# A change to a kernel

A Trainium2 kernel in raw Bass for eight cores. Each change is traced through the code before it is run; then its result is given, and at the end why.

## The inputs

From the reference program:

~~~python
D_MODEL = 1024
BATCH = 8
SEQ = 2048
DEPTH = 2
W_POOL = D_MODEL // 2
W_SSM = D_MODEL // 2
W_LRU = D_MODEL // 2
W_GMLP = D_MODEL // 2
N_BRANCH = 4
W_BRANCH = D_MODEL // 2
POOL_WINDOWS = (2, 4, 8, 16)
POOL_GROUPS = 4
POOL_GC = W_POOL // POOL_GROUPS
SSM_H = 16
SSM_G = W_SSM // SSM_H
SSM_P = 64
SSM_DT_MIN = 1e-3
SSM_DT_MAX = 1e-1
LRU_BLOCKS = 8
LRU_BC = W_LRU // LRU_BLOCKS
LRU_C = 8.0
CONV_W = 4
GMLP_CHUNK = 128
GMLP_GROUPS = 4
GMLP_GC = W_GMLP // GMLP_GROUPS
D_FF = 4 * D_MODEL
D_IN = W_POOL + W_SSM + 2 * W_LRU + 2 * W_GMLP
SPLITS = (W_POOL, W_POOL + W_SSM, W_POOL + W_SSM + W_LRU, W_POOL + W_SSM + 2 * W_LRU)
EPS = 1e-6
def setup_inputs(seed: int = 0) -> dict:
    key = jax.random.key(seed)
    it = iter(jax.random.split(key, 48))
    nk = lambda: next(it)
    f32 = jnp.float32
    def nrm(shape, scale):
        return jax.random.normal(nk(), shape, f32) * scale
    def gain(shape):
        return 1.0 + 0.05 * jax.random.normal(nk(), shape, f32)
    Dp = DEPTH
    n_idx = jnp.arange(SSM_P, dtype=f32)
    lam_re = -0.5 + 0.01 * jax.random.normal(nk(), (Dp, 2, SSM_G, SSM_P), f32)
    lam_im = jnp.pi * n_idx + 0.01 * jax.random.normal(nk(), (Dp, 2, SSM_G, SSM_P), f32)
    log_dt = jax.random.uniform(nk(), (Dp, 2, SSM_G), f32, np.log(SSM_DT_MIN), np.log(SSM_DT_MAX))
    a0 = jax.random.uniform(nk(), (Dp, 2, W_LRU), f32, 0.9, 0.999)
    s0 = a0 ** (1.0 / LRU_C)
    lru_lam = jnp.log(s0) - jnp.log1p(-s0)
    return {
        'x': nrm((BATCH, SEQ, D_MODEL), 1.0),
        'c': nrm((BATCH, D_MODEL), 1.0),
        'ada_w': nrm((Dp, D_MODEL, 6 * D_MODEL), 0.5 * D_MODEL ** -0.5),
        'ada_b': nrm((Dp, 6 * D_MODEL), 0.02),
        'norm1_g': gain((Dp, D_MODEL)),
        'w_in': nrm((Dp, D_MODEL, D_IN), D_MODEL ** -0.5),
        'pool_w': nrm((Dp, POOL_GROUPS, POOL_GC, POOL_GC), POOL_GC ** -0.5),
        'pool_scale': gain((Dp, W_POOL)),
        'ssm_lam_re': lam_re,
        'ssm_lam_im': lam_im,
        'ssm_log_dt': log_dt,
        'ssm_b_re': nrm((Dp, SSM_G, SSM_P, SSM_H), (2 * SSM_H) ** -0.5),
        'ssm_b_im': nrm((Dp, SSM_G, SSM_P, SSM_H), (2 * SSM_H) ** -0.5),
        'ssm_c_re': nrm((Dp, 2, SSM_G, SSM_H, SSM_P), (2 * SSM_P) ** -0.5),
        'ssm_c_im': nrm((Dp, 2, SSM_G, SSM_H, SSM_P), (2 * SSM_P) ** -0.5),
        'ssm_d': nrm((Dp, W_SSM), 0.5),
        'ssm_glu_w': nrm((Dp, W_SSM, W_SSM), W_SSM ** -0.5),
        'ssm_glu_b': nrm((Dp, W_SSM), 0.02),
        'lru_conv_w': nrm((Dp, CONV_W, W_LRU), CONV_W ** -0.5),
        'lru_conv_b': nrm((Dp, W_LRU), 0.02),
        'lru_wa': nrm((Dp, 2, LRU_BLOCKS, LRU_BC, LRU_BC), LRU_BC ** -0.5),
        'lru_ba': nrm((Dp, 2, W_LRU), 0.02),
        'lru_wx': nrm((Dp, 2, LRU_BLOCKS, LRU_BC, LRU_BC), LRU_BC ** -0.5),
        'lru_bx': nrm((Dp, 2, W_LRU), 0.02),
        'lru_lam': lru_lam,
        'gmlp_norm_g': gain((Dp, W_GMLP)),
        'gmlp_ws': nrm((Dp, GMLP_GROUPS, GMLP_CHUNK, GMLP_CHUNK), 0.5 * GMLP_CHUNK ** -0.5),
        'gmlp_bs': gain((Dp, GMLP_GROUPS, GMLP_CHUNK)),
        'w_branch': nrm((Dp, N_BRANCH, W_BRANCH, D_MODEL), W_BRANCH ** -0.5),
        'w_gate': nrm((Dp, D_MODEL, N_BRANCH * D_MODEL), D_MODEL ** -0.5),
        'b_gate': nrm((Dp, N_BRANCH * D_MODEL), 0.02),
        'w_out': nrm((Dp, D_MODEL, D_MODEL), D_MODEL ** -0.5),
        'norm2_g': gain((Dp, D_MODEL)),
        'w_ff1': nrm((Dp, D_MODEL, D_FF), D_MODEL ** -0.5),
        'w_ff2': nrm((Dp, D_FF, D_MODEL), D_FF ** -0.5),
        'final_g': gain((D_MODEL,)),
    }
~~~

## The kernel

This version passes the check below. Parts that the changes do not touch are left out, as marked.

~~~python
import itertools
import numpy as np
from contextlib import ExitStack
import concourse.bass as bass
import concourse.mybir as mybir
from concourse.bass_utils import run_bass_kernel_spmd
F32 = mybir.dt.float32
BF16 = mybir.dt.bfloat16
I32 = mybir.dt.int32
AF = mybir.ActivationFunctionType
ALU = mybir.AluOpType
L = 2048
# ... lines 13 to 23 left out
        self.sem = stack.enter_context(nc.semaphore(name))
# ... lines 25 to 29 left out
    def mark(self, *event):
        self.count += self.step
        self.counted[(self.name,) + event] = self.count
        return self.step
# ... lines 34 to 39 left out
    def wait_ge(self, flag, *event):
        value = flag.at(*event)
        if value > self.passed.get(flag.name, 0):
            self.e.wait_ge(flag.sem, value)
            self.passed[flag.name] = value
class Arena:
# ... lines 46 to 48 left out
        self.top = 0
        self.marks = []
        self.peak = 0
    def f32(self, cols):
        a = self.ap[:, self.top:self.top + cols]
        self.top += cols
        self.peak = max(self.peak, self.top)
        assert self.top <= self.words, f"arena overflow {self.top} > {self.words}"
        return a
    def bf16(self, cols):
        return self.f32((cols + 1) // 2).bitcast(BF16)[:, :cols]
    def push(self):
        self.marks.append(self.top)
    def pop(self):
        self.top = self.marks.pop()
def weights_in(nc):
# ... lines 65 to 71 stand in the diff
            pv=dram_in(f"pv{l}", [PVROWS, 128]),
            adaw=dram_in(f"adaw{l}", [D, 6 * D]),
            win=dram_in(f"win{l}", [D, 3072]),
            poolw=dram_in(f"poolw{l}", [4, 128, 128]),
            ssc=dram_in(f"ssc{l}", [128, 3 * 64]),
            ssb=dram_in(f"ssb{l}", [128, 2 * 32 * 16]),
            sscc=dram_in(f"sscc{l}", [128, 2 * 64 * 16]),
            ssd=dram_in(f"ssd{l}", [128, 32]),
            gluw=dram_in(f"gluw{l}", [512, 512]),
            lrubd=dram_in(f"lrubd{l}", [128, 16 * 128]),
            gng=dram_in(f"gng{l}", [128, 512]),
            gws=dram_in(f"gws{l}", [128, 4 * 128]),
            gbs=dram_in(f"gbs{l}", [1, 512]),
# ... lines 85 to 94 left out
def plan_sbuf(A):
    B = Bufs()
    B.ident = A.f32(128)
    B.onesb = A.bf16(128)
    B.pcol = [A.f32(PVROWS) for _ in range(DEPTH)]
    B.modt = [A.f32(48) for _ in range(DEPTH)]
    B.modA = [A.f32(16) for _ in range(DEPTH)]
    B.cond = A.f32(8)
    B.epsc = A.f32(1)
    B.halfpi = A.f32(1)
    B.onec = A.f32(1)
    B.magicc = A.f32(1)
    B.signs = A.f32(2)
# ... lines 108 to 113 stand in the diff
    B.xT = A.f32(8 * L).rearrange("p (c t) -> p c t", c=8)
    top = A.top
    fixed = top + 16384
# ... lines 117 to 120 left out
    B.awq = [A.f32(8 * 256).rearrange("p (k n) -> p k n", k=8) for _ in range(3)]
    B.mrow = [A.f32(256) for _ in range(2)]
    front = A.top
    B.awq += [A.f32(8 * 256).rearrange("p (k n) -> p k n", k=8) for _ in range(2)]
    B.pvt = [A.f32(256).rearrange("p (a b) -> p a b", a=2) for _ in range(DEPTH)]
    B.cbt = A.f32(128)
    B.xtok = [A.f32(D) for _ in range(3)]
    assert A.top <= fixed
    A.top = front
    B.zt = A.bf16(4 * L).rearrange("p (c i k) -> p c i k", c=4, i=8)
    B.s_rms = Bufs()
    rms_bufs(B.s_rms)
    A.top = fixed - 2048
    B.wss = A.bf16(8 * 512).rearrange("p (k n) -> p k n", k=8)
    A.top = fixed
    B.prm = A.f32(1664)
    B.pr, B.pi = [B.prm[:, i * 576:(i + 1) * 576].rearrange("p (n t) -> p n t", n=64) for i in range(2)]
    B.fre, B.fim, B.phi8, B.rho8 = [B.prm[:, 1152 + i * 64:1216 + i * 64] for i in range(4)]
    B.iot = B.prm[:, 1408:1664]
    B.ssb = A.f32(256).rearrange("p (v g h) -> p v g h", v=2, g=8)
    B.scc = A.f32(512).rearrange("p (v d g h) -> p v d g h", v=2, d=2, g=8)
    B.c1b = A.bf16(256).rearrange("p (d g h) -> p d g h", d=2, g=8)
    B.ssd = A.f32(32)
    B.dm = A.f32(128).rearrange("p (g h) -> p g h", g=8)
    B.bb = [A.f32(256).rearrange("p (d g h) -> p d g h", d=2, g=8) for _ in range(2)]
    B.bx = A.bf16(16 * 240).rearrange("p (d g m) -> p d g m", d=2, g=8)
    scr = A.top
    B.tv = [A.f32(1024) for _ in range(2)]
    B.BTo = A.bf16(16 * 192).rearrange("p (n m) -> p n m", n=16)
    B.Cst = [A.bf16(16 * 128).rearrange("p (n m) -> p n m", n=16) for _ in range(2)]
    B.kst = [A.bf16(128).rearrange("p (g h) -> p g h", g=8) for _ in range(2)]
    prep_end = A.top
    B.angs = [B.BTo.rearrange("p n m -> p (n m)")[:, i * 1024:(i + 1) * 1024] for i in range(2)]
    A.top = scr
    B.ssc = A.f32(192).rearrange("p (i n) -> p i n", i=3)
    B.par = [A.f32(64) for _ in range(6)]
    B.pw = [A.f32(576).rearrange("p (n t) -> p n t", n=64) for _ in range(4)]
    B.iot_i = A.f32(256)
    assert A.top <= prep_end
    A.top = prep_end
# ... lines 161 to 171 stand in the diff
    B.BT = [A.bf16(16 * 192).rearrange("p (n m) -> p n m", n=16) for _ in range(2)]
    B.Ca = [A.bf16(16 * 128).rearrange("p (n m) -> p n m", n=16) for _ in range(2)]
    B.Cb = [A.bf16(16 * 128).rearrange("p (n m) -> p n m", n=16) for _ in range(2)]
    B.Ml = A.bf16(32 * 128).rearrange("p (g m) -> p g m", g=32)
    B.rho = A.f32(64)
    B.cosT = [A.bf16(1024) for _ in range(2)]
    B.sinT = [A.bf16(1024) for _ in range(2)]
    B.xa = [A.bf16(1024) for _ in range(2)]
    B.xs = [A.bf16(1024) for _ in range(2)]
    B.yast = [A.bf16(512), A.bf16(512)]
    assert A.top <= top, (A.top, top)
# ... lines 183 to 202 stand in the diff
    A.top = top
    B.zrp = A.f32(L + 4)
    B.xc = A.f32(L)
    B.xcb = A.bf16(L)
    B.rr, B.ii, B.a2, B.hsum = [A.f32(L) for _ in range(4)]
    B.ycst = A.bf16(L)
    B.cl, B.cl2, B.lt1, B.lt2 = A.f32(8), A.f32(8), A.f32(8), A.f32(8)
    B.yk = A.bf16(4 * L).rearrange("p (c t) -> p c t", c=4)
    B.sgt = [A.f32(512), A.f32(512)]
    B.mtmp = [A.f32(512), A.f32(512)]
    B.wgb = [A.bf16(8 * 128).rearrange("p (k n) -> p k n", k=8) for _ in range(3)]
    B.wbb = [A.bf16(4 * 128).rearrange("p (k n) -> p k n", k=4) for _ in range(3)]
    B.wlr = [A.bf16(8 * 256).rearrange("p (k n) -> p k n", k=8) for _ in range(2)]
    B.lbd = A.bf16(16 * 128).rearrange("p (i c) -> p i c", i=16)
    A.top = top
    B.mrg = A.bf16(8 * L).rearrange("p (c t) -> p c t", c=8)
    B.xin = [A.f32(L) for _ in range(2)]
    B.wob = [A.bf16(8 * 128).rearrange("p (k n) -> p k n", k=8) for _ in range(2)]
    A.top = h_top
    B.h2 = A.bf16(8 * 1024).rearrange("p (c t) -> p c t", c=8)
    B.w1b = [A.bf16(8 * 512).rearrange("p (k n) -> p k n", k=8) for _ in range(2)]
    A.top = top
    B.w2b = [A.bf16(16 * 128).rearrange("p (k n) -> p k n", k=16) for _ in range(3)]
    B.f1 = A.bf16(16 * 1024).rearrange("p (c t) -> p c t", c=16)
    B.fsq = [A.f32(512), A.f32(512)]
    A.top += 512
    B.f_rms = Bufs()
    rms_bufs(B.f_rms)
    assert A.top == fixed
    A.top = top
    B.osq = A.bf16(8 * 512).rearrange("p (c t) -> p c t", c=8)
    B.ort = A.f32(512)
    B.yn = A.f32(8 * 512).rearrange("p (c t) -> p c t", c=8)
    B.otok = [A.f32(D), A.f32(D)]
    return B
def emit_program(table):
    nc = bass.Bass("TRN2", target_bir_lowering=False)
    x_d, cb_d, pm_d, Wd = weights_in(nc)
    out_d = nc.dram_tensor("out", [L, D], F32, kind="ExternalOutput").ap()
    zs_d = nc.dram_tensor("zsscr", [32, 16, 8, 256], BF16, kind="Internal").ap()
    yg_d = nc.dram_tensor("ygscr", [32, 16, 8, 256], BF16, kind="Internal").ap()
# ... lines 244 to 251 left out
    with ExitStack() as st:
        AW = 53000
        arena_t = st.enter_context(nc.sbuf_tensor("arena", [128, AW], F32))
        A = Arena(arena_t[:], AW)
        banks = [st.enter_context(nc.psum_tensor(f"ps{i}", [128, 512], F32))[:] for i in range(8)]
        block = st.enter_context(nc.Block())
        B = plan_sbuf(A)
# ... lines 259 to 281 left out
        w_po, w_pm, w_pw, w_gm, w_gl, w_gs, w_gb, w_bd = [flag(n, 16) for n in ("w_po", "w_pm", "w_pw", "w_gm", "w_gl", "w_gs", "w_gb", "w_bd")]
# ... lines 283 to 285 left out
        p_act = flag("p_act")
        p_dve = flag("p_dve")
# ... lines 288 to 327 left out
        yg_out = [flag(f"yg_out{i}", 16) for i in range(2)]
        yg_in = flag("yg_in", 16)
# ... lines 330 to 362 left out
            for other in joined:
                if other != who:
                    P.wait_ge(joined[other], stage)
# ... lines 366 to 380 stand in the diff
        def pe_rms(P, l, which, tt, R):
            P.wait_ge(r_sq, l, which, tt)
            if tt >= 1:
                P.wait_ge(r_rt, l, which, tt - 1)
            for c in range(8):
                mm = P.e.matmul(banks[0], lhsT=B.onesb, rhs=R.sq[:, c, :], start=c == 0, stop=c == 7)
            mm.then_inc(r_sum.sem, r_sum.mark(l, which, tt))
        def pe_mod(P, l, n):
            nb = 5 if l == 0 else 3
            if n < 24:
# ... lines 391 to 393 left out
                for kc in range(8):
                    mm = P.e.matmul(banks[6][0:1, 0:256], lhsT=B.cond[:, kc:kc + 1], rhs=B.awq[n % nb][:, kc, :], start=kc == 0, stop=kc == 7)
                mm.then_inc(mod_mm.sem, mod_mm.mark(l, n))
            if n > 0:
                P.wait_ge(mod_ev, l, n - 1)
                for c in range(2):
                    k = (n - 1) * 2 + c
                    mm = P.e.matmul(banks[5][:, k:k + 1], lhsT=B.mrow[(n - 1) % 2][0:1, c * 128:(c + 1) * 128], rhs=B.onec[0:1, 0:1], start=True, stop=True)
                mm.then_inc(mod_tr.sem, mod_tr.mark(l, n - 1))
        def pe_prep(P, l, q, s):
            pe = P.e
            pb = (banks[1], banks[7])
            for i in range(2 * (s - 3), 2 * (s - 2)) if 3 <= s <= 6 else []:
# ... lines 407 to 413 left out
                for h in range(2):
                    d, g = (i * 2 + h) // 8, (i * 2 + h) % 8
                    blk0 = 0 if d == 0 else 7
                    mm = pe.matmul(pb[i % 2][:, h * 192:(h + 1) * 192], lhsT=B.bx[:, d, g, blk0 * 16:blk0 * 16 + 128], rhs=B.ident3, start=True, stop=True)
                mm.then_inc(a_btm.sem, a_btm.mark(l, q, i))
            if s == 6:
                P.wait_ge(a_c1, l, q)
                P.wait_ge(a_bt, l, q, 6)
                for g in range(8):
                    pe.matmul(pb[0][:, g * 32:g * 32 + 16], lhsT=B.bx[:, 0, g, 0:128], rhs=B.c1b[:, 0, g, :], start=True, stop=False)
                    pe.matmul(pb[0][:, g * 32:g * 32 + 16], lhsT=B.bx[:, 1, g, 0:128], rhs=B.c1b[:, 1, g, :], start=False, stop=True)
                    mm = pe.matmul(pb[0][0:112, g * 32 + 16:g * 32 + 32], lhsT=B.bx[:, 1, g, 128:240], rhs=B.c1b[:, 1, g, :], start=True, stop=True)
                mm.then_inc(a_km.sem, a_km.mark(l, q))
        def pe_front(P, l):
            pe = P.e
            def zs_tile(tt):
                P.wait_ge(w_in, l, "wss")
                P.wait_ge(h_ok, l, 0, tt)
                for j in range(4):
                    i = tt * 4 + j
                    if i >= 3:
                        P.wait_ge(p_act if i % 2 == 1 else p_dve, l, "zs", i - 3)
                    for kc in range(8):
                        mm = pe.matmul(banks[2 + i % 3], lhsT=B.wss[:, kc, j * 128:(j + 1) * 128], rhs=B.hT[:, kc, tt * 512:(tt + 1) * 512], start=kc == 0, stop=kc == 7)
                    mm.then_inc(p_mm.sem, p_mm.mark(l, "zs", i))
# ... lines 439 to 450 left out
        def pe_mix(P, l):
            for k in range(18):
                if k > 0 and k < 16:
# ... lines 454 to 460 stand in the diff
        def pe_fill(P, l, kind, n):
            pe = P.e
            bank = fill_bank(kind, n)
            no = fill_no[kind, n]
            if no >= 2:
                P.wait_ge(p_dve if fill_of[no - 2][0] == "sv" else p_act, l, *fill_of[no - 2])
            if kind == "utok":
                P.wait_ge(w_po, l)
                for kc in range(8):
                    mm = pe.matmul(bank, lhsT=B.hT[:, kc, n * 128:(n + 1) * 128], rhs=B.wpo[:, kc, :], start=kc == 0, stop=kc == 7)
            elif kind == "gv":
                P.wait_ge(w_gm, l)
                for kc in range(8):
                    mm = pe.matmul(bank, lhsT=B.hT[:, kc, n * 128:(n + 1) * 128], rhs=B.wgm[:, kc, 512:1024], start=kc == 0, stop=kc == 7)
            elif kind == "gu":
                P.wait_ge(w_gm, l)
                j, tt = n % 4, n // 4
                for kc in range(8):
                    mm = pe.matmul(bank, lhsT=B.wgm[:, kc, j * 128:(j + 1) * 128], rhs=B.hT[:, kc, tt * 512:(tt + 1) * 512], start=kc == 0, stop=kc == 7)
            elif kind == "sv":
# ... lines 481 to 499 stand in the diff
                P.wait_ge(p_act, l, "po", n)
                mm = pe.matmul(bank, lhsT=B.pwb[:, g, :], rhs=B.pooled[n % 2], start=True, stop=True)
            mm.then_inc(p_mm.sem, p_mm.mark(l, kind, n))
        def pe_state(P, l, u):
# ... lines 504 to 509 left out
            for v in range(2):
                for g in range(4):
                    g8 = (B4 % 2) * 4 + g
                    mm = pe.matmul(banks[v * 2 + g // 2][:, (g % 2) * 256:(g % 2 + 1) * 256], lhsT=B.BT[q % 2][:, d * 8 + g8, v * 64:v * 64 + 128], rhs=B.U[q % 2][:, g8, :], start=True, stop=True)
                mm.then_inc(s_x.sem, s_x.mark(l, u) if v == 1 else s_x.mark(l, u, "X"))
        def pe_output(P, l, b):
# ... lines 516 to 522 left out
            for g in range(4):
# ... lines 524 to 526 left out
                for d in range(2):
                    pe.matmul(dst, lhsT=B.Ca[q % 2][:, d * 8 + g8], rhs=B.Pp[d][0][:, g, 1:257], start=False, stop=False)
                    mm = pe.matmul(dst, lhsT=B.Cb[q % 2][:, d * 8 + g8], rhs=B.Pp[d][1][:, g, 1:257], start=False, stop=d == 1)
                mm.then_inc(s_y.sem, s_y.mark(l, b) if g == 3 else s_y.mark(l, b, g))
        def pe_glu(P, l):
            pe = P.e
# ... lines 533 to 543 stand in the diff
            w, tt = t // 4, t % 4
            P.wait_ge(wg_in[w % 3], l, w)
            if t >= 2:
                P.wait_ge(m_sig, l, t - 2)
            for kc in range(8):
                mm = pe.matmul(banks[4 + t % 2], lhsT=B.wgb[w % 3][:, kc, :], rhs=B.hT[:, kc, tt * 512:(tt + 1) * 512], start=kc == 0, stop=kc == 7)
            mm.then_inc(m_mm.sem, m_mm.mark(l, "gate", t))
# ... lines 551 to 553 left out
            for kc in range(4):
                mm = pe.matmul(banks[6 + t % 2], lhsT=B.wbb[w % 3][:, kc, :], rhs=B.yk[:, kc, tt * 512:(tt + 1) * 512], start=kc == 0, stop=kc == 3)
            mm.then_inc(m_mm.sem, m_mm.mark(l, "proj", t))
        def pe_lru_in(P, l, j, part):
            P.wait_ge(w_lr[j % 2], l, j)
            for tt in range(4):
# ... lines 560 to 563 left out
                for kc in range(8):
                    mm = P.e.matmul(banks[tt], lhsT=B.wlr[j % 2][:, kc, part * 128:(part + 1) * 128], rhs=B.hT[:, kc, tt * 512:(tt + 1) * 512], start=kc == 0, stop=kc == 7)
                mm.then_inc(u_mm.sem, u_mm.mark(l, "zr" if part == 0 else "zg", j, tt))
# ... lines 567 to 575 left out
        def pe_merge(P, l):
# ... lines 577 to 595 left out
            for do in range(8):
                P.wait_ge(wo_in[do % 2], l, do)
                for tt in range(4):
# ... lines 599 to 601 left out
                    for kc in range(8):
                        P.wait_ge(m_mrg, l, kc, tt)
                        mm = pe.matmul(banks[i % 4], lhsT=B.wob[do % 2][:, kc, :], rhs=B.mrg[:, kc, tt * 512:(tt + 1) * 512], start=kc == 0, stop=kc == 7)
                    mm.then_inc(m_mm.sem, m_mm.mark(l, "out", i))
        def pe_program(pe):
# ... lines 607 to 615 left out
            for i in range(25):
                pe_mod(P, 0, i)
                if i < 16:
                    P.wait_ge(x_in[i % 3], i)
                    for cg in range(2):
                        bank = banks[(0, 2, 3, 4)[(i * 2 + cg) % 4]]
# ... lines 622 to 632 left out
            for l in range(DEPTH):
# ... lines 634 to 643 left out
                for p in range(4):
                    hf = p // 2
                    for fc in range(16):
                        fi = p * 4 + fc // 4
                        P.wait_ge(w1_in[fi % 2], l, fi)
                        for t2 in range(2):
# ... lines 650 to 653 left out
                            for kc in range(8):
                                mm = pe.matmul(banks[2 + g % 3], lhsT=B.w1b[fi % 2][:, kc, fc % 4 * 128:(fc % 4 + 1) * 128], rhs=B.h2[:, kc, t2 * 512:(t2 + 1) * 512], start=kc == 0, stop=kc == 7)
# ... lines 656 to 674 left out
            for tt in range(4):
# ... lines 676 to 680 left out
                for n4 in range(4):
                    n = tt * 4 + n4
                    for cg in range(2):
                        bank = banks[2 + (n * 2 + cg) % 4]
# ... lines 685 to 767 left out
        def act_mix(P, l):
# ... lines 769 to 781 left out
            def gelu_out(b):
                if b >= 2:
                    P.wait_ge(yg_out[b % 2], l, b - 2)
                for h in range(2):
                    P.wait_ge(s_y, l, b, 1) if h == 0 else P.wait_ge(s_y, l, b)
                    ev = act.activation(out=B.ygt[b % 2][:, 2 * h:2 * h + 2, :], in_=banks[4 + h].rearrange("p (g k) -> p g k", g=2), func=AF.Gelu)
                    ev.then_inc(s_yg.sem, s_yg.mark(l, b) if h == 1 else s_yg.mark(l, b, h))
            for k in range(18):
                if k > 0 and k < 16:
# ... lines 791 to 797 stand in the diff
                    states(0)
        def act_fill(P, l, kind, n):
            act = P.e
            bank = fill_bank(kind, n)
            P.wait_ge(p_mm, l, kind, n)
# ... lines 803 to 809 stand in the diff
                act.activation(out=B.gv[:, n % 8, :], in_=bank, func=AF.Gelu).then_inc(p_act.sem, p_act.mark(l, "gv", n))
                P.wait_ge(p_act, l, "gv", n)
                if n > 0:
                    P.wait_ge(p_act, l, "ssq", n - 1)
                act.activation(out=B.gsq, in_=B.gv[:, n % 8, :], func=AF.Square, accum_out=B.ssq[:, n:n + 1]).then_inc(p_act.sem, p_act.mark(l, "ssq", n))
                if n % 8 == 7:
                    P.wait_ge(p_act, l, "ssq", n)
                    act.activation(out=B.ssq[:, n - 7:n + 1], in_=B.ssq[:, n - 7:n + 1], func=AF.Sqrt, bias=B.epsc[:, 0:1], scale=1.0 / 512).then_inc(p_act.sem, p_act.mark(l, "rms", n // 8))
            elif kind == "po":
                if n >= 2:
                    P.wait_ge(p_mm, l, "ya", n - 2)
                act.activation(out=B.pooled[n % 2], in_=bank, func=AF.Copy).then_inc(p_act.sem, p_act.mark(l, "po", n))
            else:
# ... lines 823 to 825 left out
                act.activation(out=B.yast[n % 2], in_=bank, func=AF.Copy, scale=B.pcol[l][:, R_PSC + g:R_PSC + g + 1]).then_inc(p_act.sem, p_act.mark(l, "ya", n))
        def act_glu(P, l):
            for i in range(16):
                ob = i // 4
# ... lines 830 to 832 left out
                P.e.activation(out=B.sg[i % 2], in_=banks[6 + i % 2], func=AF.Sigmoid, bias=B.pcol[l][:, R_GLUB + ob:R_GLUB + ob + 1]).then_inc(s_sg.sem, s_sg.mark(l, i))
# ... lines 834 to 884 left out
            act.activation(out=B.a2, in_=B.a2, func=AF.Sqrt, scale=-1.0, bias=B.onec[:, 0:1]).then_inc(u_act.sem, u_act.mark(l, "mult", j, d))
# ... lines 886 to 988 left out
        def dve_rms(P, l, which, tt, R, mods=()):
# ... lines 990 to 1075 left out
        def dve_prep(P, l, q, s):
# ... lines 1077 to 1104 left out
            elif s < 3:
                d = s - 1
                tv = [t.rearrange("p (g j h) -> p g j h", g=8, j=8) for t in B.tv]
                ns = slice(d * 32 + q * 8, d * 32 + q * 8 + 8)
# ... lines 1109 to 1118 left out
                bx = dve.tensor_tensor(out=B.bx[:, d, :, blk0 * 16:blk0 * 16 + 128].rearrange("p g (j h) -> p g j h", j=8), in0=tv[0], in1=tv[1], op=ALU.add)
                bx.then_inc(a_bx.sem, a_bx.mark(l, q) if d == 1 else a_bx.mark(l, q, 0))
                P.wait_ge(a_bx, l, q) if d == 1 else P.wait_ge(a_bx, l, q, 0)
            elif s < 7:
                w, d = (s - 3) // 2, (s - 3) % 2
                tv = [t.rearrange("p (g j h) -> p g j h", g=8, j=8) for t in B.tv]
                ns = slice(d * 32 + q * 8, d * 32 + q * 8 + 8)
# ... lines 1126 to 1134 left out
            elif s == 7:
                bank = banks[1].rearrange("p (g e h) -> p g e h", g=16, e=2)[:, 0:8]
# ... lines 1137 to 1139 left out
                dve.tensor_tensor(out=B.kst[0], in0=B.dm, in1=bank[:, :, 0, :], op=ALU.add).then_inc(a_k.sem, a_k.mark(l, q, 0))
                dve.tensor_copy(out=B.kst[1][0:112], in_=bank[0:112, :, 1, :]).then_inc(a_k.sem, a_k.mark(l, q))
# ... lines 1142 to 1151 left out
                    tx = dve.tensor_scalar(out=B.tv[0][:, g * 256:(g + 1) * 256], in0=B.iot, scalar1=B.phi8[:, n0 + g:n0 + g + 1], scalar2=B.quarter[:, 0:1], op0=ALU.mult, op1=ALU.add)
                    tx.then_inc(a_tx.sem, a_tx.mark(l, u) if g == 3 else a_tx.mark(l, u, g))
        def dve_mix(P, l):
# ... lines 1155 to 1168 stand in the diff
            dve = P.e
            if n % 8 == 0:
                P.wait_ge(p_act, l, "rms", n // 8)
                dve.reciprocal(out=B.ssq[:, n:n + 8], in_=B.ssq[:, n:n + 8]).then_inc(p_dve.sem, p_dve.mark(l, "rr", n // 8))
            if n >= 2:
                P.wait_ge(p_mm, l, "sv", n - 2)
            P.wait_ge(gn_in, l)
            P.wait_ge(p_dve, l, "rr", n // 8)
            dve.scalar_tensor_tensor(out=B.vn[n % 2], in0=B.gv[:, n % 8, :], scalar=B.ssq[:, n:n + 1], in1=B.gng, op0=ALU.mult, op1=ALU.mult).then_inc(p_dve.sem, p_dve.mark(l, "vn", n))
        def dve_unit(P, l, u):
# ... lines 1179 to 1183 left out
            if u == 0:
                P.wait_ge(s_pool, l, "zeros")
# ... lines 1186 to 1200 left out
            off = 2 if d == 0 else 0
            for v, tr in ((0, B.cosT[b]), (1, B.sinT[b])):
                dve.tensor_tensor(out=B.Pp[d][v][:, :, off:off + 256], in0=tr.rearrange("p (g k) -> p g k", g=4), in1=B.G[b], op=ALU.mult).then_inc(
# ... lines 1204 to 1214 stand in the diff
            w, b, tt = t // 4, t % 2, t % 4
            nb, dch = w // 8, w % 8
# ... lines 1217 to 1312 left out
                    mod_add.sem, mod_add.mark(l, "A", i))
# ... lines 1314 to 1404 left out
            P.e.dma_start(out=B.wgb[b], in_=Wd[l]["wgate"][k, dch].rearrange("p (k n) -> p k n", k=8)).then_inc(wg_in[b].sem, wg_in[b].mark(l, w, "g"))
            P.e.dma_start(out=B.wbb[b], in_=Wd[l]["wbr"][k, dch].rearrange("p (k n) -> p k n", k=4)).then_inc(wg_in[b].sem, wg_in[b].mark(l, w))
        def pool_program(pool):
# ... lines 1408 to 1413 stand in the diff
            pool.memset(B.magicc, MAGIC)
            P.wait_ge(consts, "ones")
            pool.affine_select(out=B.ident, in_=B.ident, pattern=[[-1, 128]], compare_op=ALU.is_equal, fill=0.0, base=0, channel_multiplier=1).then_inc(consts.sem, consts.mark("id"))
# ... lines 1417 to 1422 left out
            for l in range(DEPTH):
                W = Wd[l]
                if l == 0:
                    pool.dma_start(out=B.wss, in_=W["win"][:, 512:1024].rearrange("(k p) n -> p k n", p=128)).then_inc(w_in.sem, w_in.mark(l, "wss"))
# ... lines 1427 to 1433 left out
                    P.wait_ge(k_out, 0, 3, 14)
                    P.wait_ge(ang_out[0], 0, 14)
# ... lines 1436 to 1451 stand in the diff
                            pool.dma_start(out=y_d[3, :, :, n * 128:(n + 1) * 128], in_=B.ydst[n % 2]).then_inc(yd_out[n % 2].sem, yd_out[n % 2].mark(l, n))
                        elif kind == "ya":
                            P.wait_ge(p_act, l, "ya", n)
                            pool.dma_start(out=y_d[0, :, n // 4, n % 4 * 512:(n % 4 + 1) * 512], in_=B.yast[n % 2]).then_inc(ya_out[n % 2].sem, ya_out[n % 2].mark(l, n))
                for i in range(2):
# ... lines 1457 to 1463 stand in the diff
                for w in range(3):
                    merge_weights(P, l, w)
# ... lines 1466 to 1470 left out
                for do in range(8):
# ... lines 1472 to 1474 left out
                    pool.dma_start(out=B.wob[do % 2], in_=W["wout"][do].rearrange("p (k n) -> p k n", k=8)).then_inc(wo_in[do % 2].sem, wo_in[do % 2].mark(l, do))
# ... lines 1476 to 1478 left out
                for p in range(4):
                    for f in range(4):
# ... lines 1481 to 1483 left out
                        pool.dma_start(out=B.w1b[fi % 2], in_=W["wff1"][p % 2 * 4 + f].rearrange("p (k n) -> p k n", k=8)).then_inc(w1_in[fi % 2].sem, w1_in[fi % 2].mark(l, fi))
                    for do in range(8):
# ... lines 1486 to 1488 left out
                        pool.dma_start(out=B.w2b[di % 3], in_=W["wff2"][do].rearrange("p (k n) -> p k n", k=32)[:, p % 2 * 16:p % 2 * 16 + 16, :]).then_inc(w2_in[di % 3].sem, w2_in[di % 3].mark(l, di))
# ... lines 1490 to 1497 left out
        def mod_weights(P, l, n):
# ... lines 1499 to 1501 left out
            P.e.dma_start(out=B.awq[n % nb], in_=Wd[l]["adaw"][:, n * 256:(n + 1) * 256].rearrange("(kc p) n -> p kc n", p=128)).then_inc(aq_in[n % nb].sem, aq_in[n % nb].mark(l, n))
# ... lines 1503 to 1548 left out
        def sp_program(sp):
# ... lines 1550 to 1558 left out
            for n in range(27):
# ... lines 1560 to 1567 left out
                if n == 4:
                    P.wait_ge(a_pw, 0)
                    sp.dma_start(out=prm_d[0], in_=B.prm).then_inc(prm_out.sem, prm_out.mark(0))
# ... lines 1571 to 1573 left out
            for l in range(DEPTH):
                W = Wd[l]
                for c in range(8):
                    sp.dma_start(out=xs_d[c], in_=B.xT[:, c, :]).then_inc(xs_out.sem, xs_out.mark(l, c))
# ... lines 1578 to 1580 left out
                for j in range(4):
                    P.wait_ge(p_act if j % 2 == 0 else p_dve, l, "zs", 12 + j)
                    sp.dma_start(out=zs_d[j * 8:(j + 1) * 8].rearrange("g h i k -> (g h) (i k)"), in_=B.zt[:, j].rearrange("p i k -> p (i k)")).then_inc(zs_out.sem, zs_out.mark(l, j))
# ... lines 1584 to 1590 left out
                sp.dma_start(out=B.rho, in_=prm_d[l, :, 1344:1408]).then_inc(rho_in.sem, rho_in.mark(l))
                sp_angles(P, l, 1)
                for j in range(8):
                    sp.dma_start(out=B.Ml[j * 16:(j + 1) * 16].rearrange("h g (i x) -> h g i x", i=8), in_=k_d[l, :, :, 7 - j:15 - j, :].rearrange("g h i x -> h g i x")).then_inc(ml_in.sem, ml_in.mark(l, j))
                sp_outs(P, l, 0)
                sp.dma_start(out=B.gng, in_=W["gng"]).then_inc(gn_in.sem, gn_in.mark(l))
                sp_units(P, l, 1)
                sp_outs(P, l, 1)
                for u in range(18):
# ... lines 1600 to 1602 left out
                    if u >= 2 and u % 2 == 0:
                        b = u // 2 - 1
                        P.wait_ge(s_yg, l, b)
# ... lines 1606 to 1621 stand in the diff
                    sp.dma_start(out=y_d[1, :, ob, :], in_=B.ybst[ob % 2]).then_inc(yb_out[ob % 2].sem, yb_out[ob % 2].mark(l, ob))
                P.wait_ge(yb_out[0], l, 2)
                P.wait_ge(yb_out[1], l, 3)
                join(P, "sp", ("glu", l))
                for j in range(4):
                    P.wait_ge(u_dve, l, "ycst", j)
                    sp.dma_start(out=y_d[2, :, j, :], in_=B.ycst).then_inc(yc_out.sem, yc_out.mark(l, j))
# ... lines 1629 to 1632 left out
                for do in range(8):
                    if do >= 2:
                        P.wait_ge(m_x, l, (do - 2) * 4 + 3)
                    sp.dma_start(out=B.xin[do % 2], in_=xs_d[do]).then_inc(x_re[do % 2].sem, x_re[do % 2].mark(l, do))
                join(P, "sp", ("merge", l))
                if l + 1 < DEPTH:
                    sp.dma_start(out=B.prm, in_=prm_d[l + 1]).then_inc(prm_in.sem, prm_in.mark(l + 1))
                    sp.dma_start(out=B.ssd, in_=Wd[l + 1]["ssd"]).then_inc(sd_in.sem, sd_in.mark(l + 1))
# ... lines 1641 to 1645 left out
            for n in range(16):
                P.wait_ge(o_act, "ot", n)
                P.wait_ge(o_dve, "ot", n)
                sp.dma_start(out=out_d[n * 128:(n + 1) * 128, :], in_=B.otok[n % 2]).then_inc(o_out[n % 2].sem, o_out[n % 2].mark(n))
# ... lines 1650 to 1657 left out
def build_program():
    _, counted = emit_program(None)
    nc, _ = emit_program(counted)
    return nc
def _pool_mats():
# ... lines 1663 to 1665 left out
    for g, w in enumerate(wins):
        def blockfor(nt_kind):
# ... lines 1668 to 1674 left out
            for t in range(Lv):
                lo = min(max(t - w // 2, 0), Lv)
                hi = min(max(t - w // 2 + w, 0), Lv)
                Pm[lo:hi, t] = 1.0 / (hi - lo)
# ... lines 1679 to 1682 left out
        out[:, g, 1, :] = Pm[t0:t0 + 128, t0:t0 + 128]
        out[:, g, 2, :] = Pm[t0 + 128:t0 + 256, t0:t0 + 128]
        Pm, t0 = blockfor("first")
# ... lines 1686 to 1692 stand in the diff
    for l in range(DEPTH):
        rows = [
            f(inp["ada_b"][l]).reshape(48, 128),
            f(inp["norm1_g"][l]).reshape(8, 128),
            f(inp["pool_scale"][l]).reshape(4, 128),
            f(inp["ssm_d"][l]).reshape(4, 128),
            f(inp["ssm_glu_b"][l]).reshape(4, 128),
            f(inp["lru_conv_w"][l]).reshape(16, 128),
            f(inp["lru_conv_b"][l]).reshape(4, 128),
            f(inp["lru_ba"][l]).reshape(8, 128),
            f(inp["lru_bx"][l]).reshape(8, 128),
# ... lines 1704 to 1723 left out
        for which, nm in enumerate(("lru_wa", "lru_wx")):
# ... lines 1725 to 1745 left out
    B = x.shape[0]
# ... lines 1747 to 1758 left out
~~~

## The check

Each version is built for the chip and then run in the instruction-level simulator with its race detector on. The run must end, and the outputs must be finite and agree with the reference within bounds. A version can fail by a data race, a semaphore race, a deadlock, NaN or inf, wrong values, a read of memory that it has not written, or a refusal by the build. The simulator fills memory that was never written with NaN and refuses most reads of bytes that still belong to an earlier tile. The race detector takes semaphore waits and drains, with what follows from them, as order. Queue order serves between TensorE's matmuls and transposes, except in the row-tile case below; on another engine it does not order a compute instruction's write after an earlier compute instruction's read, whatever the distance. It also counts as data races, when nothing orders them, two engines on one PSUM bank and 32-partition quadrant, reads included; two matmuls from different row tiles of one tiling mode into one bank and quadrant; and two Pool instructions in which different Q7 cores both read or both write the same 16 partitions, the cores being counted from each operand's start partition. A wait on an engine's compute instruction covers its earlier compute instructions. Most reads of SBUF or PSUM bytes last written under another tensor's name are refused, padding included.

## Change 1, to the kernel above

~~~diff
--- before.py
+++ after.py
@@ -65,7 +65,7 @@
     dram_in = lambda name, shape: nc.dram_tensor(name, list(shape), F32, kind="ExternalInput").ap()
     x_d = dram_in("x", [L, D])
     cb_d = dram_in("cb", [8, 128])
-    pm_d = dram_in("pm", [128, 20 * 128])
+    pm_d = dram_in("pm", [128, 28 * 128])
     Wd = []
     for l in range(DEPTH):
         Wd.append(dict(
@@ -108,6 +108,7 @@
     B.quarter = A.f32(1)
     B.turnsc = A.f32(2)
     B.ident3 = A.bf16(192)
+    B.zeros = A.bf16(128)
     h_top = A.top
     B.hT = A.bf16(8 * L).rearrange("p (c t) -> p c t", c=8)
     x_top = A.top
@@ -161,11 +162,12 @@
     A.top = fixed
     B.wgm = A.bf16(8 * 1024).rearrange("p (k n) -> p k n", k=8)
     B.wpo = A.bf16(8 * 512).rearrange("p (k n) -> p k n", k=8)
-    B.pmb = A.bf16(20 * 128).rearrange("p (g v t) -> p g v t", g=4, v=5)
+    B.pmb = A.bf16(28 * 128).rearrange("p (g v t) -> p g v t", g=4, v=7)
     B.pwb = A.bf16(4 * 128).rearrange("p (g d) -> p g d", g=4)
     B.gng = A.f32(512)
     B.gws = A.bf16(4 * 128).rearrange("p (g q) -> p g q", g=4)
     B.gbs = A.bf16(512)
+    B.wgl = A.bf16(4 * 512).rearrange("p (k n) -> p k n", k=4)
     mix2 = A.top
     A.top = x_top
     B.U = [A.bf16(8 * 256).rearrange("p (g k) -> p g k", g=8) for _ in range(2)]
@@ -183,20 +185,21 @@
     A.top = top
     B.G = [A.bf16(1024).rearrange("p (g k) -> p g k", g=4) for _ in range(2)]
     B.Pp = [[A.bf16(4 * 258).rearrange("p (g k) -> p g k", g=4) for _ in range(2)] for _ in range(2)]
-    B.guT = A.bf16(4 * L).rearrange("p (c t) -> p c t", c=4)
+    B.guT = A.bf16(4 * 1024).rearrange("p (c t) -> p c t", c=4)
+    gv_top = A.top
     B.gv = A.f32(8 * 512).rearrange("p (n c) -> p n c", n=8)
     B.utok = A.bf16(16 * 512).rearrange("p (n c) -> p n c", n=16)
     B.vn = [A.bf16(512), A.bf16(512)]
+    B.ygt = [A.bf16(1024).rearrange("p (g k) -> p g k", g=4) for _ in range(2)]
+    B.pooled = [A.bf16(512) for _ in range(2)]
+    B.ydst = [A.bf16(512).rearrange("p (g q) -> p g q", g=4) for _ in range(2)]
     assert A.top <= fixed, (A.top, fixed)
     A.top = mix2
-    B.ygt = [A.bf16(1024).rearrange("p (g k) -> p g k", g=4) for _ in range(2)]
-    B.pooled = [A.bf16(512) for _ in range(2)]
     B.gsq = A.f32(512)
     B.ssq = A.f32(16)
-    B.ydst = [A.bf16(512).rearrange("p (g q) -> p g q", g=4) for _ in range(2)]
+    A.top = gv_top
+    B.ygT = A.bf16(4 * L).rearrange("p (c i k) -> p c i k", c=4, i=8)
     A.top = x_top
-    B.ygT = A.bf16(4 * L).rearrange("p (c i k) -> p c i k", c=4, i=8)
-    B.wgl = A.bf16(4 * 512).rearrange("p (k n) -> p k n", k=4)
     B.sg = [A.f32(512), A.f32(512)]
     B.ybst = [A.bf16(L) for _ in range(2)]
     B.macc = B.xT
@@ -366,15 +369,22 @@
         def steps_at(n):
             return range(4 * max(0, n - 3) // 3, 4 * max(0, n - 2) // 3) if n < 24 else range(n + 4, n + 5)
         def fill_at(k):
+            pool4 = lambda g: [("po", g * 4), ("po", g * 4 + 1), ("ya", g * 4), ("po", g * 4 + 2), ("ya", g * 4 + 1), ("po", g * 4 + 3), ("ya", g * 4 + 2), ("ya", g * 4 + 3)]
+            sv = lambda n: [("sv", n), ("sv", n + 1)]
             if k < 4:
                 return [("gv", 2 * k), ("utok", 2 * k), ("gv", 2 * k + 1), ("utok", 2 * k + 1)]
+            if k < 6:
+                return [("gu", (k - 4) * 4 + j) for j in range(4)] + (sv(0) if k == 5 else [])
             if k < 8:
-                return [("gu", (k - 4) * 4 + j) for j in range(4)] + [("sv", 2 * (k - 5) + j) for j in range(2) if k > 4]
+                return [("utok", 4 * k - 16 + j) for j in range(4)] + sv(2 * k - 10)
             if k < 12:
-                return [("gv", 2 * k - 8), ("utok", 2 * k - 8), ("gv", 2 * k - 7), ("utok", 2 * k - 7)] + [("sv", 6 + j) for j in range(2) if k == 8]
-            g = (k - 12) * 4
-            return [("po", g), ("po", g + 1), ("ya", g), ("po", g + 2), ("ya", g + 1), ("po", g + 3), ("ya", g + 2), ("ya", g + 3), ("sv", 2 * k - 16), ("sv", 2 * k - 15)]
-        fill_no = {f: i for i, f in enumerate(f for k in range(16) for f in fill_at(k))}
+                return [("gv", 2 * k - 8), ("gv", 2 * k - 7)] + (sv(6) if k == 8 else []) + (pool4(k - 9) if 8 < k < 11 else [])
+            if k < 14:
+                return [("gu", 8 + (k - 12) * 4 + j) for j in range(4)] + (sv(8) if k == 13 else [])
+            if k < 17:
+                return (pool4(2) if k == 15 else []) + sv(2 * k - 18)
+            return pool4(3)
+        fill_no = {f: i for i, f in enumerate(f for k in range(18) for f in fill_at(k))}
         fill_of = {i: f for f, i in fill_no.items()}
         def fill_bank(kind, n):
             return banks[6 + fill_no[kind, n] % 2]
@@ -454,7 +464,7 @@
                     pe_state(P, l, k)
                 if k >= 3 and k % 2 == 1:
                     pe_output(P, l, k // 2 - 1)
-                for kind, n in fill_at(k) if k < 16 else []:
+                for kind, n in fill_at(k):
                     pe_fill(P, l, kind, n)
                 if k == 0:
                     pe_state(P, l, 0)
@@ -481,19 +491,21 @@
                 P.wait_ge(w_gs, l)
                 P.wait_ge(w_gb, l)
                 P.wait_ge(p_dve, l, "vn", n)
+                pe.matmul(bank, lhsT=B.onesb[0:1, :], rhs=B.gbs[0:1, :], start=True, stop=False)
                 for g in range(4):
-                    pe.matmul(bank[:, g * 128:(g + 1) * 128], lhsT=B.vn[n % 2][:, g * 128:(g + 1) * 128], rhs=B.gws[:, g, :], start=True, stop=False)
-                    mm = pe.matmul(bank[:, g * 128:(g + 1) * 128], lhsT=B.onesb[0:1, :], rhs=B.gbs[0:1, g * 128:(g + 1) * 128], start=False, stop=True)
+                    mm = pe.matmul(bank[:, g * 128:(g + 1) * 128], lhsT=B.vn[n % 2][:, g * 128:(g + 1) * 128], rhs=B.gws[:, g, :], start=False, stop=g == 3)
             elif kind == "po":
                 g, tt = n // 4, n % 4
                 P.wait_ge(w_pm, l)
+                P.wait_ge(w_gb, l)
                 P.wait_ge(p_act, l, "utok", 15)
-                for n4 in range(4):
-                    nt = tt * 4 + n4
-                    srcs = [ns for ns in (nt - 1, nt, nt + 1) if 0 <= ns < 16]
-                    for i, ns in enumerate(srcs):
-                        v = 0 if ns == nt - 1 else 2 if ns == nt + 1 else 3 if nt == 0 else 4 if nt == 15 else 1
-                        mm = pe.matmul(bank[:, n4 * 128:(n4 + 1) * 128], lhsT=B.utok[:, ns, g * 128:(g + 1) * 128], rhs=B.pmb[:, g, v, :], start=i == 0, stop=i == len(srcs) - 1)
+                pe.matmul(bank, lhsT=B.zeros[0:1, :], rhs=B.gbs[0:1, :], start=True, stop=False)
+                srcs = range(max(0, tt * 4 - 1), min(16, tt * 4 + 5))
+                for ns in srcs:
+                    lo, hi = max(ns - 1, tt * 4), min(ns + 1, tt * 4 + 3)
+                    v = 3 if ns == 0 else 5 if ns == 15 else 0
+                    v += lo - max(ns - 1, 0)
+                    mm = pe.matmul(bank[:, (lo - tt * 4) * 128:(hi + 1 - tt * 4) * 128], lhsT=B.utok[:, ns, g * 128:(g + 1) * 128], rhs=B.pmb[:, g, v:v + hi + 1 - lo, :].rearrange("p v t -> p (v t)"), start=False, stop=ns == srcs[-1])
             else:
                 g = n // 4
                 P.wait_ge(w_pw, l)
@@ -533,11 +545,11 @@
             P.wait_ge(w_gl, l)
             P.wait_ge(yg_in, l)
             for i in range(16):
-                ob, ti = i // 4, i % 4
+                ob, tt = i // 4, i % 4
                 if i >= 2:
                     P.wait_ge(s_sg, l, i - 2)
                 for kc in range(4):
-                    mm = pe.matmul(banks[6 + i % 2], lhsT=B.wgl[:, kc, ob * 128:(ob + 1) * 128], rhs=B.ygT[:, kc, 2 * ti:2 * ti + 2, :].rearrange("p i k -> p (i k)"), start=kc == 0, stop=kc == 3)
+                    mm = pe.matmul(banks[6 + i % 2].rearrange("p (i k) -> p i k", i=8), lhsT=B.wgl[:, kc, ob * 128:(ob + 1) * 128], rhs=B.ygT[:, kc, :, tt * 64:(tt + 1) * 64], start=kc == 0, stop=kc == 3)
                 mm.then_inc(glu_mm.sem, glu_mm.mark(l, i))
         def pe_tile(P, l, t):
             pe = P.e
@@ -791,7 +803,7 @@
                     states(k)
                 if k >= 3 and k % 2 == 1:
                     gelu_out(k // 2 - 1)
-                for kind, n in fill_at(k) if k < 16 else []:
+                for kind, n in fill_at(k):
                     if kind != "sv":
                         act_fill(P, l, kind, n)
                 if k == 0:
@@ -803,7 +815,9 @@
             if kind == "utok":
                 act.activation(out=B.utok[:, n, :], in_=bank, func=AF.Copy).then_inc(p_act.sem, p_act.mark(l, "utok", n))
             elif kind == "gu":
-                act.activation(out=B.guT[:, n % 4, n // 4 * 512:(n // 4 + 1) * 512], in_=bank, func=AF.Gelu).then_inc(p_act.sem, p_act.mark(l, "gu", n))
+                if n >= 8:
+                    P.wait_ge(p_dve, l, "sv", n // 4 * 4 - 5)
+                act.activation(out=B.guT[:, n % 4, n // 4 % 2 * 512:(n // 4 % 2 + 1) * 512], in_=bank, func=AF.Gelu).then_inc(p_act.sem, p_act.mark(l, "gu", n))
             elif kind == "gv":
                 if n >= 8:
                     P.wait_ge(p_dve, l, "vn", n - 8)
@@ -1155,14 +1169,14 @@
             for k in range(17):
                 if k > 0:
                     dve_unit(P, l, k - 1)
-                for kind, n in fill_at(k) if k < 16 else []:
+                for kind, n in fill_at(k):
                     if kind == "sv":
                         P.wait_ge(p_mm, l, "sv", n)
                         P.wait_ge(p_act, l, "gu", n // 4 * 4 + 3)
                         if n >= 2:
                             P.wait_ge(yd_out[n % 2], l, n - 2)
-                        P.e.tensor_tensor(out=B.ydst[n % 2], in0=fill_bank("sv", n).rearrange("p (g q) -> p g q", g=4), in1=B.guT[:, :, n * 128:(n + 1) * 128], op=ALU.mult).then_inc(p_dve.sem, p_dve.mark(l, "sv", n))
-                for kind, n in fill_at(k + 1) if k < 15 else []:
+                        P.e.tensor_tensor(out=B.ydst[n % 2], in0=fill_bank("sv", n).rearrange("p (g q) -> p g q", g=4), in1=B.guT[:, :, n % 8 * 128:(n % 8 + 1) * 128], op=ALU.mult).then_inc(p_dve.sem, p_dve.mark(l, "sv", n))
+                for kind, n in fill_at(k + 1):
                     if kind == "sv":
                         dve_vn(P, l, n)
         def dve_vn(P, l, n):
@@ -1204,11 +1218,11 @@
                     s_p.sem, s_p.mark(l, u) if v == 1 else s_p.mark(l, u, 0))
         def dve_glu(P, l):
             for i in range(16):
-                ob, ti = i // 4, i % 4
+                ob, tt = i // 4, i % 4
                 P.wait_ge(s_sg, l, i)
-                if i >= 8 and ti == 0:
+                if i >= 8 and tt == 0:
                     P.wait_ge(yb_out[ob % 2], l, ob - 2)
-                P.e.tensor_tensor(out=B.ybst[ob % 2].rearrange("p (k i) -> p i k", i=8)[:, 2 * ti:2 * ti + 2, :], in0=B.sg[i % 2].rearrange("p (i k) -> p i k", i=2), in1=B.ygT[:, ob, 2 * ti:2 * ti + 2, :], op=ALU.mult).then_inc(
+                P.e.tensor_tensor(out=B.ybst[ob % 2][:, tt * 512:(tt + 1) * 512].rearrange("p (k i) -> p k i", i=8), in0=B.sg[i % 2].rearrange("p (i k) -> p k i", i=8), in1=B.ygT[:, ob, :, tt * 64:(tt + 1) * 64].rearrange("p i k -> p k i"), op=ALU.mult).then_inc(
                     s_glu.sem, s_glu.mark(l, i))
         def dve_tile(P, l, t):
             dve = P.e
@@ -1408,6 +1422,7 @@
             P = Prog(pool)
             pool.memset(B.ident, 1.0).then_inc(consts.sem, consts.mark("ones"))
             pool.memset(B.onesb, 1.0)
+            pool.memset(B.zeros, 0.0)
             pool.memset(B.epsc, EPS)
             pool.memset(B.halfpi, float(np.pi / 2))
             pool.memset(B.onec, 1.0)
@@ -1436,16 +1451,17 @@
                     P.wait_ge(ang_out[1], 0, 15)
                 pool.dma_start(out=B.wgm, in_=W["win"][:, 2048:3072].rearrange("(k p) n -> p k n", p=128)).then_inc(w_gm.sem, w_gm.mark(l))
                 pool.dma_start(out=B.wpo, in_=W["win"][:, 0:512].rearrange("(k p) n -> p k n", p=128)).then_inc(w_po.sem, w_po.mark(l))
-                pool.dma_start(out=B.pmb, in_=pm_d.rearrange("p (g v t) -> p g v t", g=4, v=5)).then_inc(w_pm.sem, w_pm.mark(l))
+                pool.dma_start(out=B.pmb, in_=pm_d.rearrange("p (g v t) -> p g v t", g=4, v=7)).then_inc(w_pm.sem, w_pm.mark(l))
                 pool.dma_start(out=B.pwb, in_=W["poolw"].rearrange("g c d -> c g d")).then_inc(w_pw.sem, w_pw.mark(l))
                 pool.dma_start(out=B.gws, in_=W["gws"].rearrange("p (g q) -> p g q", g=4)).then_inc(w_gs.sem, w_gs.mark(l))
                 pool.dma_start(out=B.gbs[0:1, :], in_=W["gbs"]).then_inc(w_gb.sem, w_gb.mark(l))
+                pool.dma_start(out=B.wgl, in_=W["gluw"].rearrange("(k p) n -> p k n", p=128)).then_inc(w_gl.sem, w_gl.mark(l))
                 join(P, "pool", ("zs", l))
                 for d in range(2):
                     for v in range(2):
                         pool.memset(B.Pp[d][v][:, :, 1:2] if d == 0 else B.Pp[d][v][:, :, 256:257], 0.0)
                 pool.drain().then_inc(s_pool.sem, s_pool.mark(l, "zeros"))
-                for k in range(16):
+                for k in range(18):
                     for kind, n in fill_at(k):
                         if kind == "sv":
                             P.wait_ge(p_dve, l, "sv", n)
@@ -1457,7 +1473,6 @@
                     P.wait_ge(yd_out[i], l, 14 + i)
                     P.wait_ge(ya_out[i], l, 14 + i)
                 join(P, "pool", ("mix", l))
-                pool.dma_start(out=B.wgl, in_=W["gluw"].rearrange("(k p) n -> p k n", p=128)).then_inc(w_gl.sem, w_gl.mark(l))
                 pool.dma_start(out=B.lbd, in_=W["lrubd"].rearrange("p (i c) -> p i c", i=16)).then_inc(w_bd.sem, w_bd.mark(l))
                 for j in range(2):
                     lru_weights(P, l, j)
@@ -1606,16 +1621,20 @@
                         for i in range(8):
                             out = sp.dma_start(out=yg_d[b * 4:(b + 1) * 4, :, i, :].rearrange("g h k -> h g k"), in_=B.ygt[b % 2][i * 16:(i + 1) * 16])
                             out.then_inc(yg_out[b % 2].sem, yg_out[b % 2].mark(l, b, i) if i < 7 else yg_out[b % 2].mark(l, b))
+                        if b == 6:
+                            P.wait_ge(p_dve, l, "vn", 15)
+                            P.wait_ge(yg_out[0], l, 4)
+                            P.wait_ge(yg_out[1], l, 5)
+                            for j in range(3):
+                                sp.dma_start(out=B.ygT[:, j], in_=yg_d[j * 8:(j + 1) * 8].rearrange("g h i k -> (g h) i k")).then_inc(yg_in.sem, yg_in.mark(l, j))
                         if b in (1, 3):
                             P.wait_ge(s_x, l, (b // 2) * 4 + 3)
                             sp_units(P, l, b // 2 + 2)
                             sp_outs(P, l, b // 2 + 2)
                 P.wait_ge(yg_out[0], l, 6)
                 P.wait_ge(yg_out[1], l, 7)
+                sp.dma_start(out=B.ygT[:, 3], in_=yg_d[24:32].rearrange("g h i k -> (g h) i k")).then_inc(yg_in.sem, yg_in.mark(l))
                 join(P, "sp", ("mix", l))
-                for j in range(4):
-                    yin = sp.dma_start(out=B.ygT[:, j], in_=yg_d[j * 8:(j + 1) * 8].rearrange("g h i k -> (g h) i k"))
-                    yin.then_inc(yg_in.sem, yg_in.mark(l) if j == 3 else yg_in.mark(l, j))
                 sp_y(P, l, 0)
                 for ob in range(4):
                     P.wait_ge(s_glu, l, ob * 4 + 3)
@@ -1686,7 +1705,7 @@
         out[:, g, 3, :] = Pm[t0:t0 + 128, t0:t0 + 128]
         Pm, t0 = blockfor("last")
         out[:, g, 4, :] = Pm[t0:t0 + 128, t0:t0 + 128]
-    return np.ascontiguousarray(out.reshape(128, 20 * 128))
+    return np.ascontiguousarray(out[:, :, (2, 1, 0, 3, 0, 2, 4)].reshape(128, 28 * 128))
 def _prep_shared(inp):
     f = lambda a: np.ascontiguousarray(np.asarray(a, dtype=np.float32))
     sh = {"pm": _pool_mats()}
~~~

### Trace

1. The diff in order:
   - `pm_d` grows to 28 blocks.
   - `zeros` is a new 64-word buffer.
   - `pmb` grows to `v=7`.
   - `wgl` moves from `x_top` to after `gbs` in the `fixed` area.
   - `guT` is halved.
   - `ygt`, `pooled` and `ydst` move below `fixed`.
   - `ygT` moves onto `gv_top`.
   - `sg` and `ybst` start at `x_top`.
   - `fill_at` is rescheduled over 18 steps.
   - `sv` and `po` get bank-wide first matmuls.
   - GLU tiles are cut by token block.
   - `gu` gains a wait on `sv`.
   - `zeros` is memset.
   - The `wgl` DMA moves before `join(P, "pool", ("zs", l))`.
   - SP loads `ygT` early, three parts at `b == 6` and the last before the mix join.
   - `_pool_mats` output is reordered.

2. Schedule coverage.
   - gv: k 0-3 gives 0..7, k 8-11 gives 8..15.
   - utok: k 0-3 gives 0..7, k 6 gives 8..11, k 7 gives 12..15.
   - gu: k 4, 5, 12, 13.
   - sv: k 5 gives 0,1; k 6 gives 2,3; k 7 gives 4,5; k 8 gives 6,7; k 13-16 give 8..15.
   - pool4: k 9, 10, 15, 17.
   - Every item occurs once. PE and ACT run `range(18)`. DVE stops at k=16, and step 17 has no sv.

3. Deadlock question for the vector work. At k=15 DVE does sv 12 and 13, then vn 14 and 15, which wait for the `sv` matmuls 12 and 13 of the same k. PE's sv 12 waits vn 12, issued by DVE at k=14. SP at `b == 6` waits vn 15, after `s_yg` 6 from ACT at k=15. No cycle appears among the printed lines.

4. `guT` reuse. gu 8 waits sv `8 // 4 * 4 - 5` = 3, the last reader of half 0. gu 12 waits sv 7, the last reader of half 1. sv 9 reads columns 128..255, written by tt=2 into half 0, and waits gu 11. The new wait closes this.

5. `po` matrices. The order (2, 1, 0, 3, 0, 2, 4) gives, for a middle source, outputs ns-1, ns, ns+1.
   - tt=0, ns=0: lo=0, hi=1, v=3, which is old 3 then old 0.
   - tt=0, ns=4: lo=hi=3, v=0, which is old 2.
   - tt=3, ns=11: lo=hi=12, v=2, which is old 0.
   - tt=3, ns=15: lo=14, hi=15, v=5, which is old 2 then old 4.
   - These agree with the removed selection.

6. Accumulation. The Trainium skill's PSUM page says `first_mm` clears the bits of the whole bank and then sets them on what it writes, and that later matmuls without it add where a bit is set. The bank-wide `start=True` matmul (ones by `gbs`, or zeros by `gbs`) writes all 512 columns, so each later slice adds. `po` gained `P.wait_ge(w_gb, l)`, so `gbs` is loaded. `zeros` is memset on Pool ahead of the affine_select that marks `consts` "id"; PE's own wait on it is not printed.

7. GLU shapes. The output is [128, 8, 64], and rhs `ygT[:, kc, :, tt*64:...]` is [128, 8, 64], N=512. DVE reads `sg` as k, i and writes token k*8+i in block tt. The three operands are [128, 64, 8]. This is consistent.

8. Space below `fixed`, in words from `top`: G 1024, Pp to 3088, guT to 5136, gv to 9232, utok to 13328, vn to 13840, ygt to 14864, pooled to 15376, ydst to 15888. The limit is 16384. `ygT` takes 4096 words at 5136, exactly `gv`. Its first writer waits `p_dve` vn 15, the last reader of `gv`. vn 15 follows "rr" 1, which follows "rms" 1 and so every `ssq` read. That overlay closes.

9. Layout above `fixed`, in words from `fixed`: wgm 0-4096, wpo to 6144, pmb (3584 bf16) to 7936, pwb to 8192, gng to 8704, gws to 8960, gbs to 9216, `wgl` 9216-10240. Who else uses 9216-10240?
   - Prep: tv ends at 7200, BTo at 8736, Cst[0] at 9760, Cst[1] at 10784. The early gws, gbs and `wgl` DMAs now land on `Cst`. The printed waits ahead of them are `k_out` and `ang_out`; lines that might wait for the `Cst` DMAs are left out, so this stays open.
   - The later phase, starting at `top`, needs the next step.

10. LRU and merge layout from `top`: zrp 2052, xc 4100, xcb 5124, rr/ii/a2/hsum to 13316, ycst 14340, the four small ones 14372, yk 18468, sgt 19492, mtmp 20516, wgb 22052, wbb 22820, wlr 24868, `lbd` 24868-25892. Subtracting 16384 puts `lbd` at `fixed` + 8484-9508. `wgl` begins at 9216. The two share 292 words, 1168 bytes per partition: all of `wgl` kc=0 (256 words) and the first 72 columns of kc=1. `wlr` ends at 8484 and misses it.

11. Does anything order the two? Pool, right after `join(P, "pool", ("mix", l))`, issues `pool.dma_start(out=B.lbd, ...)`; the hunk shows those lines adjacent with no wait between. `join` waits for the other engines at stage "mix" only. `pe_glu` waits `w_gl` and `yg_in`, then reads `wgl` in 64 matmuls. Could `pe_glu` be complete before PE signals "mix"? In the passing version the `wgl` DMA itself followed Pool's mix join and `pe_glu` waited for it, so PE must signal "mix" before those matmuls; otherwise that version would hang. Pool therefore learns nothing of the GLU reads before it writes `lbd`. Earlier `wgl` sat at `x_top`, away from `lbd`, so the order did not matter.

12. Consequence. A DMA write and PE reads touch the same SBUF bytes with no semaphore path between them. The Trainium skill describes the engines as independent, synchronising only through semaphores, and a DMA as landed only at its full increment; `w_bd` tells the LRU readers, but nothing holds the DMA back. If the data lands first, the gate is also wrong (lru weights in place of `gluw`), but the race is there on every schedule.

13. Another candidate: `ygT` at `top` + 5136-9232 also lies under xcb, rr, ii and a2. Whether LRU work starts before GLU ends is in lines left out, so no weight is put on it.

14. Weighing: the `lbd` over `wgl` overlap is certain from printed sizes and adjacent lines, and it is met in layer 0 at GLU. The open points (`Cst`, `ygT` under LRU) would give the same class. Wrong values would be only the side effect. The forecast is a data race reported between the `lbd` DMA and the GLU matmuls.

Verdict before the run: it fails with a data race (chance of passing: 4 in 100).

### Result

The version failed with a data race.

~~~text
RaceCondition: Single-core race (core 0)
WRITE(arena) without proper synchronization with prior op READ(arena) which is PE instruction #1806, but this WRITE is only synchronized with PE instructions through #1805. The current op is SDMA packets on SWDGE queue 0 (qPoolDynamic) engines 0,1,2,3,4,5,6,7,8,9,10,11,12,13,14,15 (#88 on engine 0).
Prior Instruction I-2238 :  PE Matmult out=[dt.float32@ps6_set:[[512, 128], [1, 512]]] in=[dt.bfloat16@arena_set+61058:[[106000, 128], [256, 8], [1, 64]], dt.bfloat16@arena_set+101986:[[106000, 128], [1, 128]]] start_tensor_calc=True stop_tensor_calc=False tile_size=(128, 128) tile_position=(0, 0) 
Current Instruction I-22394 :  PL DMACopy out=[dt.bfloat16@arena_set+100522:[[106000, 128], [1, 2048]]] in=[dt.float32@lrubd0_set:[[2048, 128], [1, 2048]]] queue=qPoolDynamic mode=Copy oob_is_err=True cce_op=AluOpType.bypass single_packet=False ant_dge_precooked=False  update:S[w_bd]+=16
~~~

## Trying a fix

Steps 10 and 11 found it. The WRITE is the `lbd` DMA, I-22394, at bf16 offset 100522; the READ, PE #1806, is the first GLU matmul, with `wgl` at 101986, 732 words later, so 292 words overlap. Pool knows PE through #1805 only and must wait for GLU's last matmul.

~~~diff
--- before.py
+++ after.py
@@ -1474,7 +1474,8 @@
                     P.wait_ge(ya_out[i], l, 14 + i)
                 join(P, "pool", ("mix", l))
-                pool.dma_start(out=B.lbd, in_=W["lrubd"].rearrange("p (i c) -> p i c", i=16)).then_inc(w_bd.sem, w_bd.mark(l))
                 for j in range(2):
                     lru_weights(P, l, j)
+                P.wait_ge(glu_mm, l, 15)
+                pool.dma_start(out=B.lbd, in_=W["lrubd"].rearrange("p (i c) -> p i c", i=16)).then_inc(w_bd.sem, w_bd.mark(l))
                 for w in range(3):
                     merge_weights(P, l, w)
~~~

`glu_mm` event 15 covers all 64 reads of `wgl`, so the `lbd` write is ordered behind them. `wlr` misses `wgl` and may load first. GLU needs nothing that Pool issues after this wait, so a deadlock is unlikely. No address changes. What remains is `ygT` under `rr`, `ii` and 12 words of `a2`, likely closed by the "glu" join, and the `Cst` overlay in layer 1; both rest partly on left-out lines. Chance of passing: 76 in 100.

The patched version passed the check.

The run confirms that the detector accepts the wait before the `lbd` DMA and that no deadlock follows; the patched version was not run on a chip. The patch cures the fault. It gives up the overlap of the `lbd` load, and of the loads of the three `merge_weights` calls queued behind it, with GLU. The "glu" join as a guard for `ygT` was a guess at left-out lines. Moving `lru_weights` ahead was not tested alone.

## Why change 1 failed

The deciding rule is the checker's: a DMA write must be ordered after an engine's earlier read of the same bytes, by semaphore waits or drains and what follows from them. The Trainium skill likewise says the engines synchronise only through semaphores.

Before the change, `wgl` lay in the `x_top` area, away from `lbd`, so the mix join was enough for the `lbd` line.

A chip could be harmed too: nothing holds the DMA back, so LRU weights can replace `gluw` values before PE reads them (not run).

The trace in hindsight. The forecast was right, and steps 10 and 11 decided it.

Step 13 is false in "also lies under xcb": `xcb` ends at `top` + 5124 and `ygT` starts at 5136, so only `rr`, `ii` and the first 12 words of `a2` share bytes with it. In step 1 "from `x_top`" and in step 11 "sat at `x_top`" should be `x_top` + 4096, after the old `ygT`.

Steps 9 and 13 rested on left-out lines. The patched version keeps both overlays: gws, gbs and `wgl` on the prep buffers, and `ygT` under the LRU buffers. Neither was reported there, so both doubts close for that version under the check.

To carry over. When a buffer moves into a region that several phases overlay, add up every phase's layout in one unit. For each overlap, check that the later phase's writes, by DMA or by an engine, are ordered after the last use of the bytes they cover. A join serves only if every last use of those bytes is ordered before one of the signals that it waits for, or before the joining engine's own drain.
